# A change to a kernel

A Trainium2 kernel in raw Bass. Each change is traced through the code before it is run; then its result is given, and at the end why.

## The inputs

From the reference program:

~~~python
D_MODEL = 2048
BATCH = 1
SEQ = 256
DEPTH = 2
HEAD_DIM = 128
ATTN_HEADS = 12
ATTN_WIDTH = ATTN_HEADS * HEAD_DIM
DILATION_PATTERNS = ((128, 1), (512, 4), (2048, 16))
ATTN_BLOCK = 128
CONV_WIDTH = 1536
CONV_KERNEL = 3
RET_HEADS = 12
RET_HEAD_DIM = 128
RET_WIDTH = RET_HEADS * RET_HEAD_DIM
RET_CHUNK = 128
ROPE_BASE = 10000.0
NORM_EPS = 1e-6
IN_WIDTHS = (ATTN_WIDTH, ATTN_WIDTH, ATTN_WIDTH, ATTN_WIDTH,
             CONV_WIDTH, CONV_WIDTH, CONV_WIDTH, CONV_WIDTH,
             RET_WIDTH, RET_WIDTH, RET_WIDTH, RET_WIDTH,
             D_MODEL, D_MODEL, D_MODEL)
N_IN = sum(IN_WIDTHS)
kernel_name = "hybrid_dilated_conv_retention_gated_merge"
_drawn_inputs = setup_inputs
def setup_inputs(seed: int = 0) -> dict:
    key = jax.random.key(seed)
    ks = jax.random.split(key, 11)
    f32 = jnp.float32
    x = jax.random.normal(ks[0], (BATCH, SEQ, D_MODEL), f32)
    pre_norm_g = 1.0 + 0.1 * jax.random.normal(ks[1], (DEPTH, D_MODEL), f32)
    post_norm_g = 1.0 + 0.1 * jax.random.normal(ks[2], (DEPTH, D_MODEL), f32)
    w_in = jax.random.normal(ks[3], (DEPTH, D_MODEL, N_IN), f32) * (D_MODEL ** -0.5)
    conv_w = jax.random.normal(ks[4], (DEPTH, CONV_KERNEL, CONV_WIDTH), f32) * (CONV_KERNEL ** -0.5)
    conv_b = 0.02 * jax.random.normal(ks[5], (DEPTH, CONV_WIDTH), f32)
    w_branch_a = jax.random.normal(ks[6], (DEPTH, ATTN_WIDTH, D_MODEL), f32) * (ATTN_WIDTH ** -0.5)
    w_branch_c = jax.random.normal(ks[7], (DEPTH, CONV_WIDTH, D_MODEL), f32) * (CONV_WIDTH ** -0.5)
    w_branch_r = jax.random.normal(ks[8], (DEPTH, RET_WIDTH, D_MODEL), f32) * (RET_WIDTH ** -0.5)
    w_out = jax.random.normal(ks[9], (DEPTH, D_MODEL, D_MODEL), f32) * (D_MODEL ** -0.5)
    return {"x": x, "pre_norm_g": pre_norm_g, "post_norm_g": post_norm_g, "w_in": w_in,
            "conv_w": conv_w, "conv_b": conv_b, "w_branch_a": w_branch_a,
            "w_branch_c": w_branch_c, "w_branch_r": w_branch_r, "w_out": w_out}
def setup_inputs(seed=0):
    import zlib
    import numpy as np
    out = dict(_drawn_inputs(seed))
    spreads = {}
    factors = {'conv_b': 3.398}
    for name, (base, spread) in spreads.items():
        noise = np.random.default_rng([zlib.crc32(name.encode()), seed]).standard_normal(out[name].shape)
        drawn = base * np.exp(spread * noise) if base else spread * noise
        out[name] = __import__('jax').numpy.asarray(drawn.astype(out[name].dtype))
    for name, factor in factors.items():
        out[name] = (out[name] * factor).astype(out[name].dtype)
    return out
~~~

## The kernel

This version passes the check below. Parts that the changes do not touch are left out, as marked.

~~~python
import math
from contextlib import ExitStack
import numpy as np
import concourse.bass as bass
from concourse import mybir
F32 = mybir.dt.float32
F32R = mybir.dt.float32r
ALU = mybir.AluOpType
ACT = mybir.ActivationFunctionType
AX_X = mybir.AxisListType.X
P = 128
DEPTH = 2
D_MODEL = 2048
SEQ = 256
TILES = SEQ // P
WIDTH = 1536
# ... lines 17 to 20 left out
COLS = 512
HPB = COLS // P
GROUPS = WIDTH // COLS
OUT_BLOCKS = D_MODEL // COLS
KT = D_MODEL // P
# ... lines 26 to 32 stand in the diff
SECTION = {"attention": {"q": 0, "k": 1, "v": 2, "z": 3},
           "conv": {"u": 4, "b": 5, "c": 6, "z": 7},
           "retention": {"q": 8, "k": 9, "v": 10, "z": 11}}
ROLES = {"attention": "vqkz", "conv": "ucbz", "retention": "vqkz"}
GATES_AT = 12 * GROUPS
STEPS = {"attention": HPB + HPB // 2,
# ... lines 39 to 47 left out
for _name, _n in CONST_PARTS:
    CONST_AT[_name] = (CONST_COLS, CONST_COLS + _n)
    CONST_COLS += _n
PARAM_COLS = KT + 4 * KT_MIX
def layer_blocks():
    blocks = []
    for b, mixer in enumerate(MIXERS):
# ... lines 55 to 62 left out
    for j in range(OUT_BLOCKS):
        blocks.append(("w_out", COLS * j, KT, ("out", "", "", j)))
# ... lines 65 to 94 stand in the diff
X_HALVES = 2 * OUT_BLOCKS - 1
EARLY = SPLIT_SLOTS
LAST = NBLOCKS - 1
X_ORDER = ((0, 0), (0, 1), (1, 0), (1, 1), (0, 2), (1, 2), (0, 3), (1, 3))
XT_PARTS = ((0, 1), (1, 2)) + tuple((k, k + HALF) for k in range(HALF, KT, HALF))
# ... lines 100 to 116 stand in the diff
TURNS = ((0, 3), (3, 6), (6, 9), (9, 12), (12, 14), (14, 16))
def due(table, offset=0):
    out = {}
    for mixer, whats in table.items():
# ... lines 121 to 134 left out
DVE_DUE = due({
    "attention": pieces("q", 2 * B) + pieces("k", 3 * B) + [("scores", 4 * B), ("sums", 4 * B + 2)]
                 + pieces("probs", 4 * B + 3) + [("values", 5 * B + 3)] + pieces("z", 5 * B + 4) + [("out", 6 * B + 2)],
    "conv": pieces("prod", 2 * B) + [("conv0", 2 * B + 6), ("conv1", 2 * B + 7), ("conv2", 3 * B),
# ... lines 139 to 159 stand in the diff
        "attention": w_attention.rearrange("l (k p) n -> p (l k) n", p=P),
        "conv": w_conv.rearrange("l (k p) n -> p (l k) n", p=P),
# ... lines 162 to 166 left out
    with ExitStack() as ctx:
        def sb(name, shape, dt=F32):
            return ctx.enter_context(nc.sbuf_tensor(name, shape, dt))
        def sem(name):
            return ctx.enter_context(nc.semaphore(name))
        raw = sb("raw", [P, RAW_SLOTS, CHUNK * COLS])
        w_lead = sb("w_lead", [P, SPLIT_SLOTS, HALF * COLS], F32R)
        w_trail = sb("w_trail", [P, SPLIT_SLOTS, HALF * COLS], F32R)
        hT_lead = sb("hT_lead", [P, KT, SEQ], F32R)
        hT_trail = sb("hT_trail", [P, KT, SEQ], F32R)
        oT_lead = sb("oT_lead", [P, KT_MIX, SEQ], F32R)
# ... lines 178 to 193 stand in the diff
        exponent = sb("exponent", [P, 8])
        ps = [ctx.enter_context(nc.psum_tensor(f"ps{i}", [P, COLS], F32)) for i in range(8)]
# ... lines 196 to 199 left out
        gamma_q = const("gamma_q").rearrange("p (h t) -> p h t", t=TILES)
# ... lines 201 to 206 stand in the diff
            at = l * PARAM_COLS + KT + i * KT_MIX + ch
            return par_all[:, at:at + 1]
        def conv_bias(l, ch):
            return tap(l, 3, ch)
        x_ssq, x_sum, x_rstd = stat[:, 56:64], stat[:, 0:2], stat[:, 2:4]
# ... lines 212 to 218 left out
        raw_in = [sem(f"raw_in{i}") for i in range(RAW_SLOTS)]
        lead_ready = sem("lead_ready")
        trail_ready = sem("trail_ready")
        half_done = sem("half_done")
        evicted = [sem(f"evicted{i}") for i in range(2)]
        side_ready = sem("side_ready")
        drained = [sem(f"drained{i}") for i in range(SIDE_BANKS)]
# ... lines 226 to 236 left out
        zeroed = sem("zeroed")
        post_gain_in = sem("post_gain_in")
# ... lines 239 to 270 left out
        y_sum_ready = sem("y_sum_ready")
# ... lines 272 to 287 stand in the diff
            return evicted[n % 2], l * (TILES * NBLOCKS // 2) + TILES * (n // 2 + 1)
        def step_no(l, m):
            return l * SIDE_STEPS + m - X_STEPS
# ... lines 291 to 297 stand in the diff
            return drained[bank_no(l, m)], step_no(l, m) // SIDE_BANKS + 1
        def x_no(t, j):
            return X_ORDER.index((t, j))
        def x_added(l, t, j):
            return x_new[j], (l - 1) * TILES + t + 1
# ... lines 303 to 311 left out
        merged_tiles = count(merged_ready, 2 * TILES * OUT_BLOCKS)
        def turned(l, what, mixer, g):
            if what == "probs":
                return probs_turned, len(TURNS) * (l * GROUPS + g + 1)
            if what == "prod":
                return prod_turned, len(TURNS) * (l * GROUPS + g + 1)
            if what == "z":
# ... lines 319 to 324 stand in the diff
            return TILES * group_no[mixer, g] + t + 1
        def merge_lead_no(j, t):
            return TILES * 3 * GROUPS + TILES * j + t + 1
        def bank(n, t):
            return ps[2 * (n % 2) + t]
        def side(l, m):
            return ps[4 + bank_no(l, m)]
        def tok(t):
            return slice(t * P, (t + 1) * P)
# ... lines 334 to 343 left out
        def _(sp):
            def xT_load(part):
                a, b = XT_PARTS[part]
                if part in XT_BEHIND:
                    sp.wait_ge(xT_in[XT_BEHIND[part]], 16)
# ... lines 349 to 359 stand in the diff
                        if i > 0:
                            continue
                        cols = [BLOCKS[m][1] for m in range(PAIRED)]
# ... lines 363 to 370 left out
                    if l == 0 and i < PIECES:
# ... lines 372 to 374 left out
                        raw_load(l, name, tiles, col, c, HALF, CHUNK, i, raw_in[i])
                        continue
# ... lines 377 to 385 stand in the diff
                            sp.dma_start(gates[:, :, cols], x_rows[:, :, cols]).then_inc(residual_in[j], 16)
            for t in range(TILES):
                for j in range(OUT_BLOCKS):
                    if t == 0 or j % 2 == 0:
                        cols = slice(COLS * j, COLS * (j + 1))
# ... lines 391 to 394 left out
        def _(pool):
            def wait(semaphore, value):
                pool.wait_ge(semaphore, value)
                pool.sem_inc(pool_passed, 1)
            def rstd(src, mean_sem, mean_value, dst, width, n):
                pool.tensor_scalar(dst, src, 1.0 / width, EPS, ALU.mult, ALU.add).then_inc(mean_sem, 1)
# ... lines 401 to 410 stand in the diff
                for j in range(OUT_BLOCKS if l else 0):
                    cols = slice(COLS * j, COLS * (j + 1))
                    wait(*x_added(l, TILES - 1, j))
# ... lines 414 to 423 stand in the diff
                                       ALU.pow).then_inc(y_rstd_ready, 1)
            pool.wait_ge(residual_out, 16 * OUT_BLOCKS * (DEPTH - 1))
        @block.tensor
        def _(pe):
# ... lines 428 to 468 left out
            def wait_stationary(l, n, k, tiles):
# ... lines 470 to 475 left out
                elif kind == "branch" and j == 0 and k == 0:
                    done = TILES * GROUPS * (MIXERS.index(mixer) + 1)
                    pe.wait_ge(out_trail, l * (TILES * GROUPS * len(MIXERS)) + done)
                elif kind == "out" and j == 0 and k % HPB == 0 and k // HPB < MERGE_TURNED:
                    pe.wait_ge(merged_trail, TILES * (MERGE_TURNED * l + k // HPB + 1))
# ... lines 481 to 512 stand in the diff
                    last.then_inc(half_done, 1)
                elif h == HALVES - 1:
                    last.then_inc(early_done, 1)
            def x_step(l, t, j):
                pe.wait_ge(*x_added(l, t, j))
# ... lines 518 to 554 left out
                    x_step(l + 1, t, j)
# ... lines 556 to 565 stand in the diff
                if l == 0 and h < FINE:
                    for k in range(HALF):
                        cols = slice(k * COLS, (k + 1) * COLS)
# ... lines 569 to 575 stand in the diff
                if n == 0:
                    act.wait_ge(x_rstd_ready, l + 1)
                if kind == "mix":
                    copy_to = {("attention", "v"): v_sb, ("attention", "q"): q_sb, ("attention", "k"): k_sb,
                               ("conv", "u"): v_sb, ("conv", "b"): k_sb}.get((mixer, role))
                    if copy_to is not None:
# ... lines 582 to 585 left out
                        for t in range(TILES):
                            act.activation(copy_to[:, t, :], bank(n, t)[:, :], ACT.Copy,
                                           scale=x_rstd[:, t:t + 1]).then_inc(evicted[n % 2], 1)
                    elif role == "z":
                        act.wait_ge(*done_block(l, n))
# ... lines 591 to 596 stand in the diff
                        if l > 0:
                            act.wait_ge(residual_out, l * (16 * OUT_BLOCKS))
                    for t in range(TILES):
                        act.activation(gates[:, t, COLS * j:COLS * (j + 1)], bank(n, t)[:, :],
                                       ACT.Sigmoid, scale=x_rstd[:, t:t + 1]).then_inc(evicted[n % 2], 1)
                elif kind == "out":
# ... lines 603 to 608 stand in the diff
                               accum_out=y_ssq[t][:, j:j + 1]).then_inc(y_squared, 1)
            def lead_of_step(l, s, dst):
                act.wait_ge(*step_ready(l, s))
                act.activation(dst, heads4(side(l, s)[:, :]), ACT.Copy).then_inc(out_lead, 1)
# ... lines 613 to 654 left out
            for l in range(DEPTH):
# ... lines 656 to 661 left out
                else:
# ... lines 663 to 678 left out
                    x_lead_of(l, 0, 3)
# ... lines 680 to 690 stand in the diff
                        for t in range(TILES):
                            if l == 0:
# ... lines 693 to 698 stand in the diff
                    if h in EVICT_DUE:
                        evict(l, EVICT_DUE[h])
# ... lines 701 to 724 left out
            for j in range(1, OUT_BLOCKS, 2):
                cols = slice(COLS * j, COLS * (j + 1))
                act.wait_ge(*x_added(DEPTH, 1, j))
                act.dma_start(out_rows[:, 1, cols], gates[:, 1, cols]).then_inc(output_out, 16)
# ... lines 729 to 737 stand in the diff
                        if k < HALF - 1:
# ... lines 739 to 741 left out
                        dve.tensor_tensor(w_trail[:, s, cols], raw[:, i, part + k * COLS:part + (k + 1) * COLS],
                                          w_lead[:, s, cols].bitcast(F32),
# ... lines 744 to 751 stand in the diff
                for t in range(TILES):
                    src = bank(n, t)[:, :].rearrange("p (h s f) -> p h s f", h=HPB, s=2)
                    sin_part = work2[:, 1, :].rearrange("p (h s f) -> p h s f", h=HPB, s=2)
                    if t > 0:
                        dve.wait_ge(*rotated_tiles(l, TILES * (2 * g + "qk".index(role)) + t))
# ... lines 757 to 768 left out
            def evict(l, n):
# ... lines 770 to 780 left out
                elif kind == "mix" and mixer == "retention":
                    dve.wait_ge(*done_block(l, n))
                    for t in range(TILES):
                        gv = gamma_v[:, HPB * j:HPB * (j + 1), t].unsqueeze(2).to_broadcast((P, HPB, P))
                        dve.scalar_tensor_tensor(heads4(v_sb[:, t, :]), heads4(bank(n, t)[:, :]),
                                                 x_rstd[:, t:t + 1], gv, ALU.mult, ALU.mult).then_inc(evicted[n % 2], 1)
                elif kind == "mix" and role == "c":
                    dve.wait_ge(*moved_out(l, n - 1))
                    dve.wait_ge(*done_block(l, n))
# ... lines 790 to 799 stand in the diff
                        dve.tensor_tensor(dst[:, t, cols], bank(n, t)[:, :], gates[:, t, cols],
                                          ALU.mult).then_inc(evicted[n % 2], 1)
                    if b > 0:
                        dve.wait_ge(*moved_out(l, n))
# ... lines 804 to 924 left out
            def turn(l, what, mixer, g, piece):
                n0 = first_block(mixer, g)
                src = {"q": q_sb, "k": k_sb, "prod": q_sb, "z": z_sb, "probs": probs}[what]
                if what == "probs":
                    dst, done = probsT, probs_turned
                elif what == "prod":
# ... lines 931 to 936 stand in the diff
                        dve.wait_ge(out_trail, TILES * before)
                    if what == "probs":
                        dve.wait_ge(exp_ready, l * (HPB * GROUPS) + HPB * (g + 1))
# ... lines 940 to 961 left out
            def x_trail_of(l, t, j):
                m = x_no(t, j)
                dve.wait_ge(x_lead, (l - 1) * X_STEPS + (m + 1))
                for i in range(HPB):
                    k = HPB * j + i
                    last = dve.scalar_tensor_tensor(hT_trail[:, k, tok(t)], side(l, m)[:, head(i)],
# ... lines 968 to 981 stand in the diff
                dve.scalar_tensor_tensor(hT_trail[:, k, :], xT_sb[:, k, :], pre_gain(0, k),
                                         hT_lead[:, k, :].bitcast(F32), ALU.mult, ALU.subtract).then_inc(xT_trail, 1)
            def add_y(l, t, j):
                cols = slice(COLS * j, COLS * (j + 1))
# ... lines 986 to 990 left out
            for l in range(DEPTH):
# ... lines 992 to 998 left out
                else:
# ... lines 1000 to 1022 left out
                    split_trail(l, 5)
                    x_trail_of(l, 0, 3)
# ... lines 1025 to 1035 stand in the diff
                                          ALU.add).then_inc(x_sum_ready, 1)
                    if h in EVICT_DUE:
# ... lines 1038 to 1074 left out
    held = np.zeros((SEQ, SEQ))
# ... lines 1076 to 1084 left out
    half = P // 2
# ... lines 1086 to 1095 left out
def kernel(x, pre_norm_g, post_norm_g, w_in, conv_w, conv_b, w_branch_a, w_branch_c, w_branch_r, w_out):
# ... lines 1097 to 1102 left out
    arrays = {
# ... lines 1104 to 1107 left out
        "params": params.reshape(P, DEPTH * PARAM_COLS),
# ... lines 1109 to 1115 stand in the diff
    build(nc, *aps, out)
    result = run_bass_kernel_spmd(nc, [arrays], core_ids=[0])
    return result.results[0]["out"].reshape(1, SEQ, D_MODEL)
~~~

## The check

Each version is built for the chip and then run in the instruction-level simulator with its race detector on. The run must end, and the outputs must be finite and agree with the reference within bounds. A version can fail by a data race, a semaphore race, a deadlock, NaN or inf, wrong values, a read of memory that it has not written, or a refusal by the build. The simulator fills memory that was never written with NaN and refuses most reads of bytes that still belong to an earlier tile. The race detector takes semaphore waits and drains, with what follows from them, as order. Queue order serves between TensorE's matmuls and transposes, except in the row-tile case below; on another engine it does not order a compute instruction's write after an earlier compute instruction's read, whatever the distance. It also counts as data races, when nothing orders them, two engines on one PSUM bank and 32-partition quadrant, reads included; two matmuls from different row tiles of one tiling mode into one bank and quadrant; and two Pool instructions in which different Q7 cores both read or both write the same 16 partitions, the cores being counted from each operand's start partition. A wait on an engine's compute instruction covers its earlier compute instructions. Most reads of SBUF or PSUM bytes last written under another tensor's name are refused, padding included.

## Change 1, to the kernel above

~~~diff
--- before.py
+++ after.py
@@ -26,7 +26,7 @@
 KT_MIX = WIDTH // P
 CHUNK = 4
 HALF = 2
-RAW_SLOTS = 4
+RAW_SLOTS = 5
 SPLIT_SLOTS = 4
 SIDE_BANKS = 4
 MIXERS = ("attention", "conv", "retention")
@@ -65,30 +65,94 @@
     return blocks
 BLOCKS = layer_blocks()
 NBLOCKS = len(BLOCKS)
-FIRST_HALF = [0]
-for _b in BLOCKS:
-    FIRST_HALF.append(FIRST_HALF[-1] + _b[2] // HALF)
-HALVES = FIRST_HALF[-1]
-CHUNKS = HALVES * HALF // CHUNK
-BLOCK_OF = [n for n, _b in enumerate(BLOCKS) for _ in range(_b[2] // HALF)]
+PER_BLOCK_GROUP = len(ROLES["attention"])
+MIXER_BLOCKS = PER_BLOCK_GROUP * GROUPS + 2 * OUT_BLOCKS
+def first_block(mixer, g):
+    return MIXER_BLOCKS * MIXERS.index(mixer) + PER_BLOCK_GROUP * g
+PAIRS = [first_block(m, GROUPS) + 2 for m in MIXERS]
+PAIR_OF = {n + i: n for n in PAIRS for i in range(2)}
+PRODUCTS = {"p1": ((0, 0), None), "q5": ((0, 0), (1, 0)), "p6": ((0, 0), (1, 1)), "p7": ((1, 0), (1, 1)),
+            "q3": ((1, 1), None), "p2": ((0, 1), None), "q4": ((0, 0), (0, 1))}
+PAIR_ORDER = ("p1", 0, "q5", 0, "p6", 0, "p7", 0, "q3", 1, "p2", 1, "q4", 1, 1)
+PAIR_CHUNK_ORDER = ((0, 0), (1, 0), (0, 2), (1, 1), (0, 3), (1, 2), (0, 1), (1, 3))
+SUM_AFTER = {"q5": "p1", "p6": "q5", "p7": "p6", "q4": "p2"}
+def layer_units():
+    units, n = [], 0
+    while n < NBLOCKS:
+        if n in PAIRS:
+            at = [2 * CHUNK, 2 * CHUNK]
+            for step in PAIR_ORDER:
+                if step in PRODUCTS:
+                    units += [(step, n, part) for part in range(CHUNK // HALF)]
+                else:
+                    units.append(("half", n + step, at[step]))
+                    at[step] += HALF
+            n += 2
+        else:
+            units += [("half", n, k) for k in range(0, BLOCKS[n][2], HALF)]
+            n += 1
+    return units
+UNITS = layer_units()
+HALVES = len(UNITS)
+def touches(n, unit):
+    kind, m, _at = unit
+    return m == n if kind == "half" else n in (m, m + 1)
+FIRST_HALF = [min(h for h, u in enumerate(UNITS) if touches(n, u)) for n in range(NBLOCKS)] + [HALVES]
+LAST_HALF = [max(h for h, u in enumerate(UNITS) if touches(n, u)) for n in range(NBLOCKS)]
+UNIT_AT = {u: h for h, u in enumerate(UNITS)}
+FIRST_NORMAL = [min(h for h, u in enumerate(UNITS) if u[:2] == ("half", n)) for n in range(NBLOCKS)]
 PAIRED = 2
 PAIR_CHUNKS = PAIRED * KT // CHUNK
 CROSSED = PAIRED * CHUNK // HALF
 FINE = 3
-def chunk_of(l, h):
-    if l == 0 and h < CROSSED:
-        return h % PAIRED, h // PAIRED
-    return divmod(h, CHUNK // HALF)
 def place(l, h):
-    n = BLOCK_OF[h]
     if l > 0 or h >= PAIR_CHUNKS * CHUNK // HALF:
-        return n, HALF * (h - FIRST_HALF[n])
-    i, part = chunk_of(l, h)
-    return i % PAIRED, CHUNK * (i // PAIRED) + HALF * part
-CHUNK_LIST = [(n, c) for n, _b in enumerate(BLOCKS) for c in range(_b[2] // CHUNK)]
+        return UNITS[h]
+    i, part = (h % PAIRED, h // PAIRED) if h < CROSSED else divmod(h, CHUNK // HALF)
+    return "half", i % PAIRED, CHUNK * (i // PAIRED) + HALF * part
+def layer_chunks():
+    chunks, n = [], 0
+    while n < NBLOCKS:
+        if n in PAIRS:
+            chunks += [(n + i, c) for i, c in PAIR_CHUNK_ORDER]
+            n += 2
+        else:
+            chunks += [(n, c) for c in range(BLOCKS[n][2] // CHUNK)]
+            n += 1
+    return chunks
+CHUNK_LIST = layer_chunks()
+CHUNKS = len(CHUNK_LIST)
 PAIRED_LIST = [(i % PAIRED, i // PAIRED) for i in range(PAIR_CHUNKS)] + CHUNK_LIST[PAIR_CHUNKS:]
-PER_BLOCK_GROUP = len(ROLES["attention"])
-MIXER_BLOCKS = PER_BLOCK_GROUP * GROUPS + 2 * OUT_BLOCKS
+def chunk_list(l):
+    return CHUNK_LIST if l else PAIRED_LIST
+def chunk_and_part(l, h):
+    kind, n, at = place(l, h)
+    if kind == "half":
+        return chunk_list(l).index((n, at // CHUNK)), at % CHUNK // HALF
+    (i, c), _added = PRODUCTS[kind]
+    return CHUNK_LIST.index((n + i, c)), at
+def last_use():
+    uses = {}
+    for l in range(DEPTH):
+        for h in range(HALVES):
+            i, _part = chunk_and_part(l, h)
+            uses[l, i] = h
+            kind, n, at = place(l, h)
+            if kind in PRODUCTS and PRODUCTS[kind][1] is not None and at == 0:
+                i, c = PRODUCTS[kind][1]
+                uses[l, CHUNK_LIST.index((n + i, c))] = h
+    return uses
+LAST_USE = last_use()
+def raw_slots():
+    free_at, held, out = [None] * RAW_SLOTS, [0] * RAW_SLOTS, {}
+    for l in range(DEPTH):
+        for i in range(CHUNKS):
+            s = min(range(RAW_SLOTS), key=lambda s: (free_at[s] is not None, free_at[s] or (0, 0), s))
+            out[l, i] = s, held[s], free_at[s]
+            free_at[s] = l, LAST_USE[l, i]
+            held[s] += 1
+    return out
+SLOT_OF = raw_slots()
 AHEAD = SPLIT_SLOTS
 def split_before(j):
     return [0] if j == 0 else [2 * j - 1, 2 * j]
@@ -100,17 +164,17 @@
 XT_BEHIND = {2: 1, 3: 2}
 PIECES = 3
 WARM = 4
-def first_block(mixer, g):
-    return MIXER_BLOCKS * MIXERS.index(mixer) + PER_BLOCK_GROUP * g
+PAIR_STEPS = 2
 def step0(mixer, g):
     before = X_STEPS
     for m in MIXERS[:MIXERS.index(mixer)]:
-        before += GROUPS * STEPS[m]
+        before += GROUPS * STEPS[m] + PAIR_STEPS
     return before + g * STEPS[mixer]
-MERGE_STEP0 = step0("retention", GROUPS)
+def pair_step(n):
+    return step0(BLOCKS[n][3][1], GROUPS)
+MERGE_STEP0 = step0("retention", GROUPS) + PAIR_STEPS
 SIDE_STEPS = MERGE_STEP0 + MERGE_STEPS
 assert NBLOCKS % 2 == 0
-assert HALVES % SPLIT_SLOTS == 0 and CHUNKS % RAW_SLOTS == 0
 B = KT // HALF
 SQ = 32
 QUADS = P // SQ
@@ -139,21 +203,27 @@
              ("gate", 4 * B)] + pieces("z", 4 * B + 1) + [("product", 4 * B + 6), ("out", 4 * B + 7)],
     "retention": pieces("q", 2 * B) + pieces("k", 3 * B) + [("scores", 3 * B + 7), ("values", 4 * B + 3),
                   ("norm", 4 * B + 4), ("gate", 4 * B + 5)] + pieces("z", 4 * B + 6) + [("out", 5 * B + 4)]}, AHEAD)
-EVICT_DUE = {FIRST_HALF[n + 1] - 1 + AHEAD: n for n in range(NBLOCKS - 1)}
+EVICT_DUE = {LAST_HALF[n] + AHEAD: n for n in range(NBLOCKS - 1)}
 VALUES_LATE = 4
 for _n in [first_block("attention", g) for g in range(1, GROUPS)] + [first_block("conv", 0)]:
-    EVICT_DUE[FIRST_HALF[_n + 1] - 1 + AHEAD + VALUES_LATE] = EVICT_DUE.pop(FIRST_HALF[_n + 1] - 1 + AHEAD)
+    EVICT_DUE[LAST_HALF[_n] + AHEAD + VALUES_LATE] = EVICT_DUE.pop(LAST_HALF[_n] + AHEAD)
 SQUARES_FROM = B + 3
 X_AFTER = {5: (0, 1), 6: (2, 3)}
-EVICT_DUE[SQUARES_FROM + OUT_BLOCKS + 2] = EVICT_DUE.pop(FIRST_HALF[1] - 1 + AHEAD)
+EVICT_DUE[SQUARES_FROM + OUT_BLOCKS + 2] = EVICT_DUE.pop(LAST_HALF[0] + AHEAD)
 MERGE_BLOCK0 = first_block("retention", GROUPS) + OUT_BLOCKS
-MERGE_AT = [FIRST_HALF[MERGE_BLOCK0 + j + 1] for j in range(OUT_BLOCKS)]
+MERGE_AT = [LAST_HALF[MERGE_BLOCK0 + j] + 1 for j in range(OUT_BLOCKS)]
 MERGE_DUE = {MERGE_AT[j] + 2: j for j in range(MERGE_TURNED, OUT_BLOCKS)}
 MERGE_DRAIN_DUE = {h + AHEAD: j for h, j in MERGE_DUE.items()}
 MERGE_TURN_DUE = {MERGE_AT[j] + i + AHEAD: (j, i) for j in range(MERGE_TURNED) for i in range(len(TURNS))}
 MERGE_LEAD_DUE = {MERGE_AT[j] + len(TURNS) + AHEAD: j for j in range(MERGE_TURNED)}
 MERGE_TRAIL_DUE = {h + 1: j for h, j in MERGE_LEAD_DUE.items()}
 RESIDUAL_DUE = FIRST_HALF[MERGE_BLOCK0 + OUT_BLOCKS] + AHEAD + 1
+FORMS = {"p6": 0, "q3": 1, "p7": 2, "q5": 3}
+FORM_STEPS = ("whole", "sums", "lead", "trail")
+FORMS_FROM = 2 * B
+PAIR_COPY_DUE = {UNIT_AT[kind, n, 1] + AHEAD: (kind, n) for n in PAIRS for kind in ("p1", "p6", "p7")}
+PAIR_REST_DUE = {UNIT_AT[kind, n, 1] + AHEAD + 1: (kind, n) for n in PAIRS for kind in ("p6", "p7")}
+SUM_DUE = {UNIT_AT[before, n, 1]: (kind, n) for n in PAIRS for kind, before in SUM_AFTER.items()}
 def build(nc, x, xT, w_in, w_attention, w_conv, w_retention, w_out, post_g, params, consts, out):
     weights = {
         "w_in": w_in.rearrange("l (k p) n -> p (l k) n", p=P),
@@ -178,16 +248,18 @@
         oT_trail = sb("oT_trail", [P, KT_MIX, SEQ], F32R)
         merged = sb("merged", [P, TILES, D_MODEL])
         gates = sb("gates", [P, TILES, D_MODEL])
-        post_gain = sb("post_gain", [P, D_MODEL])
-        v_sb = sb("v_sb", [P, TILES, COLS])
-        q_sb = sb("q_sb", [P, TILES, COLS])
+        vq_sb = sb("vq_sb", [P, 2, TILES, COLS])
+        v_sb, q_sb = vq_sb[:, 0], vq_sb[:, 1]
+        post_gain = vq_sb[:, :, :, :].rearrange("p a t c -> p (a t c)")
         k_sb = sb("k_sb", [P, TILES, COLS])
         z_sb = sb("z_sb", [P, TILES, COLS])
         qT = sb("qT", [P, HPB, SEQ])
         kT = sb("kT", [P, HPB, SEQ])
-        prodT = sb("prodT", [P, HPB, 2 + SEQ])
         probs = sb("probs", [P, HPB, 3 * P])
         probsT = sb("probsT", [P, HPB, 3 * P])
+        prodT = probsT[:, :, 0:2 + SEQ]
+        sh_lead = sb("sh_lead", [P, len(FORMS), CHUNK, P], F32R)
+        sh_trail = sb("sh_trail", [P, len(FORMS), CHUNK, P], F32R)
         par_all = sb("par_all", [P, DEPTH * PARAM_COLS])
         cst = sb("cst", [P, CONST_COLS])
         stat = sb("stat", [P, 80])
@@ -201,6 +273,7 @@
         gamma_v = const("gamma_v").rearrange("p (h t) -> p h t", t=TILES)
         rope = {n: const(n).rearrange("p (t f) -> p t f", t=TILES) for n in ("cos", "sin", "neg_sin")}
         xT_sb = merged[:, :, :].rearrange("p t c -> p (t c)").rearrange("p (k s) -> p k s", s=SEQ)
+        forms = merged[:, 0, :].rearrange("p (f k s) -> p f k s", f=len(FORMS), k=CHUNK)
         def pre_gain(l, k):
             return par_all[:, l * PARAM_COLS + k:l * PARAM_COLS + k + 1]
         def tap(l, i, ch):
@@ -272,16 +345,28 @@
         y_rstd_ready = sem("y_rstd_ready")
         residual_out = sem("residual_out")
         output_out = sem("output_out")
+        summed = sem("summed")
+        form_summed = sem("form_summed")
+        form_lead = sem("form_lead")
+        form_trail = sem("form_trail")
+        pair_copied = sem("pair_copied")
+        pair_rest = sem("pair_rest")
+        gate_ready = sem("gate_ready")
         sp_passed = sem("sp_passed")
         pool_passed = sem("pool_passed")
         def chunk_landed(l, i):
-            return raw_in[i % RAW_SLOTS], l * (16 * CHUNKS // RAW_SLOTS) + 16 * (i // RAW_SLOTS + 1)
+            slot, before, _free = SLOT_OF[l, i]
+            return raw_in[slot], 16 * (before + 1)
+        def split_done(l, h):
+            return trail_ready, l * HALVES + h + 1
         def done_half(l, h):
             return half_done, l * HALVES + (SPLIT_SLOTS + h + 1)
         def done_block(l, n):
             if l == 0 and n < PAIRED:
-                return done_half(l, max(h for h in range(FIRST_HALF[PAIRED]) if place(l, h)[0] == n))
-            return done_half(l, FIRST_HALF[n + 1] - 1)
+                return done_half(l, max(h for h in range(FIRST_HALF[PAIRED]) if place(l, h)[1] == n))
+            return done_half(l, LAST_HALF[n])
+        def done_product(l, kind, n):
+            return done_half(l, UNIT_AT[kind, n, CHUNK // HALF - 1])
         def moved_out(l, n):
             return evicted[n % 2], l * (TILES * NBLOCKS // 2) + TILES * (n // 2 + 2)
         def bank_free(l, n):
@@ -291,7 +376,8 @@
         def bank_no(l, m):
             return step_no(l, m) % SIDE_BANKS
         def step_ready(l, m):
-            return side_ready, step_no(l, m) + 1
+            pairs = l * len(PAIRS) + sum(pair_step(n) < m for n in PAIRS)
+            return side_ready, step_no(l, m) + 1 - PAIR_STEPS * pairs
         def step_drained(l, m):
             return drained[bank_no(l, m)], step_no(l, m) // SIDE_BANKS + 2
         def side_bank_free(l, m):
@@ -319,6 +405,8 @@
                 return z_turned, len(TURNS) * (l * 3 * GROUPS + group_no[mixer, g] + 1)
             i = GROUPS * (mixer == "retention") + g
             return {"q": q_turned, "k": k_turned}[what], len(TURNS) * (l * 2 * GROUPS + i + 1)
+        def pair_no(l, n):
+            return l * len(PAIRS) + PAIRS.index(n)
         def merge_step(j, t):
             return MERGE_STEP0 + TILES * (j - MERGE_TURNED) + t
         def lead_no(mixer, g, t):
@@ -349,11 +437,11 @@
                 sp.dma_start(xT_sb[:, a:b, :], xT[:, a:b, :]).then_inc(xT_in[part], 16)
             def raw_load(l, name, tiles, col, c, a, b, i, done):
                 sp.dma_start(
-                    raw[:, i % RAW_SLOTS, a * COLS:b * COLS].rearrange("p (k n) -> p k n", k=b - a),
+                    raw[:, SLOT_OF[l, i][0], a * COLS:b * COLS].rearrange("p (k n) -> p k n", k=b - a),
                     weights[name][:, l * tiles + c * CHUNK + a:l * tiles + c * CHUNK + b, col:col + COLS],
                 ).then_inc(done, 16)
             for l in range(DEPTH):
-                for i, (n, c) in enumerate(CHUNK_LIST if l else PAIRED_LIST):
+                for i, (n, c) in enumerate(chunk_list(l)):
                     name, col, tiles, _what = BLOCKS[n]
                     with_x = l == 0 and n == 0
                     if l == 0 and i < PAIRED:
@@ -377,9 +465,13 @@
                     if with_x:
                         xT_load(2 * c + 1)
                         xT_load(2 * c + 2)
-                    sp.wait_ge(trail_ready, l * HALVES + (2 * i + 2) + (l == 0 and i == RAW_SLOTS))
+                    slot, _before, free_at = SLOT_OF[l, i]
+                    if free_at is not None:
+                        sp.wait_ge(*split_done(*free_at))
+                    elif i >= PIECES + 1:
+                        sp.wait_ge(*split_done(0, PIECES - 1))
                     sp.sem_inc(sp_passed, 1)
-                    raw_load(l, name, tiles, col, c, 0, CHUNK, i, raw_in[i % RAW_SLOTS])
+                    raw_load(l, name, tiles, col, c, 0, CHUNK, i, raw_in[slot])
                     if l == 0 and i in X_AFTER:
                         for j in X_AFTER[i]:
                             cols = slice(COLS * j, COLS * (j + 1))
@@ -401,10 +493,9 @@
                 pool.wait_ge(mean_sem, mean_value)
                 return pool.tensor_tensor(dst, dst, exponent[:, 0:n], ALU.pow)
             pool.memset(exponent[:, :], -0.5).then_inc(zeroed, 1)
-            pool.memset(prodT[:, :, 0:2], 0.0).then_inc(zeroed, 1)
             for t in range(TILES):
                 pool.memset(y_ssq[t][:, OUT_BLOCKS:], EPS).then_inc(zeroed, 1)
-            pool.wait_ge(zeroed, 2 + TILES)
+            pool.wait_ge(zeroed, 1 + TILES)
             pool.wait_ge(half_done, SPLIT_SLOTS + 6)
             pool.dma_start(cst[:, :], consts).then_inc(tables_in, 16)
             for l in range(DEPTH):
@@ -414,10 +505,10 @@
                     pool.dma_start(out_rows[:, :, cols], gates[:, :, cols]).then_inc(residual_out, 16)
                 wait(x_sum_ready, l + 1)
                 rstd(x_sum, x_mean, l + 1, x_rstd, D_MODEL, 2).then_inc(x_rstd_ready, 1)
-                pool.dma_start(post_gain[:, :], post_g[l:l + 1, :].to_broadcast((P, D_MODEL))).then_inc(post_gain_in, 16)
                 for g in range(GROUPS):
                     wait(o_ssq_ready, l * GROUPS + (g + 1))
                     rstd(o_ssq, o_mean, l * GROUPS + (g + 1), o_rstd, P, 8).then_inc(o_rstd_ready, 1)
+                pool.dma_start(post_gain, post_g[l:l + 1, :].to_broadcast((P, D_MODEL))).then_inc(post_gain_in, 16)
                 for t in range(TILES):
                     wait(y_sum_ready, TILES * l + t + 1)
                     pool.tensor_tensor(y_rstd[:, t:t + 1], y_sum[:, t:t + 1], exponent[:, 0:1],
@@ -481,32 +572,73 @@
                 elif kind == "out" and j == 0 and k % HPB == 0:
                     for t in range(TILES):
                         pe.wait_ge(*step_drained(l, merge_step(k // HPB, t)))
+            def product(l, h, what, n, part):
+                slot = (l * HALVES + h) % SPLIT_SLOTS
+                shared, again = pair_step(n), False
+                if part == 0:
+                    if what == "p1":
+                        pe.wait_ge(*side_bank_free(l, shared))
+                    elif what == "q5":
+                        pe.wait_ge(*side_bank_free(l, shared + 1))
+                        pe.wait_ge(form_trail, TILES * (l + 1))
+                    elif what in ("p6", "p7"):
+                        pe.wait_ge(pair_copied, 2 * pair_no(l, n) + 1 + (what == "p7"))
+                    elif what == "q3":
+                        pe.wait_ge(*bank_free(l, n + 1))
+                pe.wait_ge(*split_done(l, h))
+                if what in ("p1", "p6", "p7"):
+                    acc, again = side(l, shared), what != "p1"
+                elif what == "q5":
+                    acc = side(l, shared + 1)
+                else:
+                    acc = {"q3": bank(n + 1, 0), "p2": bank(n, 0), "q4": bank(n, 1)}[what]
+                for i in range(HALF):
+                    k = HALF * part + i
+                    if what in FORMS:
+                        lead, trail = sh_lead[:, FORMS[what], k, :], sh_trail[:, FORMS[what], k, :]
+                    else:
+                        k_of, t = {"p1": (k, 0), "p2": (CHUNK + k, 0), "q4": (CHUNK + k, 1)}[what]
+                        lead, trail = hT_lead[:, k_of, tok(t)], hT_trail[:, k_of, tok(t)]
+                    wl = w_lead[:, slot, i * COLS:(i + 1) * COLS]
+                    wt = w_trail[:, slot, i * COLS:(i + 1) * COLS]
+                    opens = k == 0 and what in ("p1", "q5", "q3")
+                    closes = k == CHUNK - 1 and what != "q3"
+                    pe.matmul(acc[:, :], lead, wl, start=opens, stop=False, skip_group_check=again)
+                    pe.matmul(acc[:, :], lead, wt, start=False, stop=False, skip_group_check=again)
+                    last = pe.matmul(acc[:, :], trail, wl, start=False, stop=closes, skip_group_check=again)
+                last.then_inc(half_done, 1)
             def multiply(l, h, tiles=(0, 1), amid=None):
-                n, k0 = place(l, h)
+                what, n, k0 = place(l, h)
+                if what in PRODUCTS:
+                    product(l, h, what, n, k0)
+                    return
                 kind = BLOCKS[n][3][0]
                 lead, trail = (oT_lead, oT_trail) if kind == "branch" else (hT_lead, hT_trail)
-                slot = h % SPLIT_SLOTS
+                slot = (l * HALVES + h) % SPLIT_SLOTS
+                first = UNITS.index(("half", n, k0)) == FIRST_NORMAL[n]
+                begun = n in PAIR_OF and n != PAIR_OF[n]
                 wait_stationary(l, n, k0, tiles)
-                if k0 == 0 and tiles[0] == 0:
+                if first and not begun and tiles[0] == 0:
                     pe.wait_ge(*bank_free(l, n))
                 if l == 0 and h < FINE:
                     pe.wait_ge(first_trail, h + 1)
                 else:
-                    pe.wait_ge(trail_ready, l * HALVES + (2 * RAW_SLOTS + h + 1))
+                    pe.wait_ge(*split_done(l, h))
                 for i in range(HALF):
                     if l == 0 and (n == 0 or h < FINE) and i > 0:
                         if n == 0:
                             wait_stationary(l, n, k0 + i, tiles)
-                        pe.wait_ge(trail_ready, 2 * RAW_SLOTS + h + 1)
+                        pe.wait_ge(*split_done(l, h))
                     k = k0 + i
                     wl = w_lead[:, slot, i * COLS:(i + 1) * COLS]
                     wt = w_trail[:, slot, i * COLS:(i + 1) * COLS]
                     for t in tiles:
                         acc = bank(n, t)[:, :]
-                        pe.matmul(acc, lead[:, k, tok(t)], wl, start=(k == 0), stop=False)
+                        opens = first and i == 0 and not (begun and t == 0)
+                        closes = k == BLOCKS[n][2] - 1 and (n not in PAIR_OF or begun)
+                        pe.matmul(acc, lead[:, k, tok(t)], wl, start=opens, stop=False)
                         pe.matmul(acc, lead[:, k, tok(t)], wt, start=False, stop=False)
-                        last = pe.matmul(acc, trail[:, k, tok(t)], wl, start=False,
-                                         stop=(k == BLOCKS[n][2] - 1))
+                        last = pe.matmul(acc, trail[:, k, tok(t)], wl, start=False, stop=closes)
                     if amid is not None and i == 0:
                         x_step(*amid)
                 if tiles[-1] == TILES - 1:
@@ -556,10 +688,13 @@
         @block.scalar
         def _(act):
             def split_lead(l, h):
-                i, part = chunk_of(l, h)
+                what, n, _at = place(l, h)
+                i, part = chunk_and_part(l, h)
                 part = part * HALF * COLS
                 if l == 0 and part == 0 and 0 < i < PIECES:
                     act.wait_ge(lead_half_in[i], 16)
+                elif what in SUM_AFTER and part == 0:
+                    act.wait_ge(summed, len(SUM_AFTER) * pair_no(l, n) + list(SUM_AFTER).index(what) + 1)
                 elif part == 0 or (l == 0 and i < PIECES):
                     act.wait_ge(*chunk_landed(l, i))
                 act.wait_ge(half_done, l * HALVES + (h + 1))
@@ -569,7 +704,7 @@
                         act.activation(w_lead[:, h, cols], raw[:, i, part + k * COLS:part + (k + 1) * COLS],
                                        ACT.Copy).then_inc(lead_ready if k == HALF - 1 else first_lead, 1)
                     return
-                act.activation(w_lead[:, h % SPLIT_SLOTS, :], raw[:, i % RAW_SLOTS, part:part + HALF * COLS],
+                act.activation(w_lead[:, (l * HALVES + h) % SPLIT_SLOTS, :], raw[:, SLOT_OF[l, i][0], part:part + HALF * COLS],
                                ACT.Copy).then_inc(lead_ready, 1)
             def evict(l, n):
                 kind, mixer, role, j = BLOCKS[n][3]
@@ -591,6 +726,12 @@
                         for t in range(TILES):
                             act.activation(z_sb[:, t, :], bank(n, t)[:, :], ACT.Sigmoid,
                                            scale=x_rstd[:, t:t + 1]).then_inc(sig_ready, 1)
+                elif kind == "gate" and n in PAIR_OF:
+                    act.wait_ge(*moved_out(l, n))
+                    for t in range(TILES):
+                        cols = slice(COLS * j, COLS * (j + 1))
+                        act.activation(gates[:, t, cols], gates[:, t, cols], ACT.Sigmoid,
+                                       scale=x_rstd[:, t:t + 1]).then_inc(gate_ready, 1)
                 elif kind == "gate":
                     act.wait_ge(*done_block(l, n))
                     if mixer == MIXERS[0] and j == 0:
@@ -603,6 +744,22 @@
                     act.wait_ge(*done_block(l, n))
                     for t in range(TILES):
                         square_y(l, n, t)
+            def pair_copy(l, what, n):
+                mixer, j = BLOCKS[n][3][1], BLOCKS[n][3][3]
+                t, col = {"p1": (0, j), "p6": (0, j + 1), "p7": (1, j)}[what]
+                act.wait_ge(*done_product(l, what, n))
+                if what == "p1" and mixer != MIXERS[0]:
+                    act.wait_ge(*merged_tiles(l, TILES * (OUT_BLOCKS * (MIXERS.index(mixer) - 1) + j + 2)))
+                dst = gates[:, t, COLS * col:COLS * (col + 1)]
+                copied = act.activation(dst, side(l, pair_step(n))[:, :], ACT.Copy)
+                if what == "p7":
+                    copied.then_inc(drained[bank_no(l, pair_step(n))], 1)
+                else:
+                    copied.then_inc(pair_copied, 1)
+            def form_lead_of(l):
+                act.wait_ge(form_summed, 5 * (l + 1))
+                for t in range(TILES):
+                    act.activation(sh_lead[:, 2 * t:2 * t + 2], forms[:, 2 * t:2 * t + 2], ACT.Copy).then_inc(form_lead, 1)
             def square_y(l, n, t):
                 j = BLOCKS[n][3][3]
                 act.activation(z_sb[:, t, :], bank(n, t)[:, :], ACT.Square, scale=D_MODEL ** -0.5,
@@ -680,11 +837,15 @@
                     split_lead(l, 6)
                     x_lead_of(l, 1, 3)
                 for h in range(X_HALVES if l else 1, HALVES + AHEAD):
-                    if l == 0 and h < FIRST_HALF[PAIRED] and place(l, h)[0] == 0:
-                        for k in range(place(l, h)[1], place(l, h)[1] + HALF):
+                    if l == 0 and h < FIRST_HALF[PAIRED] and place(l, h)[1] == 0:
+                        for k in range(place(l, h)[2], place(l, h)[2] + HALF):
                             xT_lead_of(k)
+                    if h in PAIR_COPY_DUE:
+                        pair_copy(l, *PAIR_COPY_DUE[h])
                     if h < HALVES:
                         split_lead(l, h)
+                    if h == FORMS_FROM + FORM_STEPS.index("lead"):
+                        form_lead_of(l)
                     if 0 <= h - SQUARES_FROM < OUT_BLOCKS:
                         j = h - SQUARES_FROM
                         cols = slice(COLS * j, COLS * (j + 1))
@@ -693,6 +854,8 @@
                                 act.wait_ge(residual_in[j], 16)
                             else:
                                 act.wait_ge(*x_added(l, TILES - 1, j))
+                                if j == 1:
+                                    act.wait_ge(*x_added(l, TILES - 1, OUT_BLOCKS - 1))
                             c = OUT_BLOCKS * t + j
                             act.activation((v_sb, q_sb, k_sb, z_sb)[j][:, t, :], gates[:, t, cols], ACT.Square,
                                            accum_out=x_ssq[:, c:c + 1]).then_inc(x_squared, 1)
@@ -729,9 +892,9 @@
         @block.vector
         def _(dve):
             def split_trail(l, h):
-                i, part = chunk_of(l, h)
+                i, part = chunk_and_part(l, h)
                 part = part * HALF * COLS
-                s = h % SPLIT_SLOTS
+                s = (l * HALVES + h) % SPLIT_SLOTS
                 if l == 0 and h < FINE:
                     for k in range(HALF):
                         cols = slice(k * COLS, (k + 1) * COLS)
@@ -744,8 +907,50 @@
                                           ALU.subtract).then_inc(trail_ready if k == HALF - 1 else first_trail, 1)
                     return
                 dve.wait_ge(lead_ready, l * HALVES + (h + 1))
-                dve.tensor_tensor(w_trail[:, s, :], raw[:, i % RAW_SLOTS, part:part + HALF * COLS],
+                dve.tensor_tensor(w_trail[:, s, :], raw[:, SLOT_OF[l, i][0], part:part + HALF * COLS],
                                   w_lead[:, s, :].bitcast(F32), ALU.subtract).then_inc(trail_ready, 1)
+            def chunk_sum(l, what, n):
+                into, added = [CHUNK_LIST.index((n + i, c)) for i, c in PRODUCTS[what]]
+                dst = raw[:, SLOT_OF[l, into][0], :]
+                dve.wait_ge(*split_done(l, UNIT_AT[SUM_AFTER[what], n, CHUNK // HALF - 1]))
+                dve.wait_ge(*chunk_landed(l, into))
+                dve.wait_ge(*chunk_landed(l, added))
+                dve.tensor_tensor(dst, dst, raw[:, SLOT_OF[l, added][0], :], ALU.add).then_inc(summed, 1)
+            def pair_rest_of(l, what, n):
+                j, shared = BLOCKS[n][3][3], pair_step(n)
+                t, col = {"p6": (0, j + 1), "p7": (1, j)}[what]
+                if what == "p6":
+                    dve.wait_ge(*done_product(l, "q5", n))
+                    dve.wait_ge(pair_copied, 2 * pair_no(l, n) + 2)
+                else:
+                    dve.wait_ge(*step_drained(l, shared))
+                rest = dve.tensor_tensor(gates[:, t, COLS * (j + 1):COLS * (j + 2)], side(l, shared + 1)[:, :],
+                                         gates[:, t, COLS * col:COLS * (col + 1)], ALU.subtract)
+                if what == "p6":
+                    rest.then_inc(pair_rest, 1)
+                else:
+                    rest.then_inc(drained[bank_no(l, shared + 1)], 1)
+            def form_work(l, what):
+                f11, f12, f21, f22 = [forms[:, f] for f in range(len(FORMS))]
+                if what == "whole":
+                    for t in range(TILES):
+                        k = slice(0, 2 * CHUNK)
+                        dve.tensor_tensor(forms[:, 2 * t:2 * t + 2].rearrange("p f k s -> p (f k) s"),
+                                          hT_lead[:, k, tok(t)].bitcast(F32), hT_trail[:, k, tok(t)].bitcast(F32),
+                                          ALU.add).then_inc(form_summed, 1)
+                elif what == "sums":
+                    dve.wait_ge(form_summed, 5 * l + 2)
+                    dve.tensor_tensor(f22, f21, f22, ALU.subtract).then_inc(form_summed, 1)
+                    dve.tensor_tensor(f21, f11, f21, ALU.subtract)
+                    dve.wait_ge(form_summed, 5 * l + 3)
+                    dve.tensor_tensor(f11, f22, f11, ALU.subtract).then_inc(form_summed, 1)
+                    dve.wait_ge(form_summed, 5 * l + 4)
+                    dve.tensor_tensor(f12, f12, f11, ALU.add).then_inc(form_summed, 1)
+                elif what == "trail":
+                    for t in range(TILES):
+                        dve.wait_ge(form_lead, TILES * l + t + 1)
+                        dve.tensor_tensor(sh_trail[:, 2 * t:2 * t + 2], forms[:, 2 * t:2 * t + 2],
+                                          sh_lead[:, 2 * t:2 * t + 2].bitcast(F32), ALU.subtract).then_inc(form_trail, 1)
             def rotate(l, n, g, role):
                 dst = q_sb if role == "q" else k_sb
                 dve.wait_ge(*done_block(l, n))
@@ -790,10 +995,25 @@
                     for t in range(TILES):
                         dve.scalar_tensor_tensor(q_sb[:, t, :], bank(n, t)[:, :], x_rstd[:, t:t + 1],
                                                  v_sb[:, t, :], ALU.mult, ALU.mult).then_inc(evicted[n % 2], 1)
+                elif kind == "gate" and n in PAIR_OF:
+                    dve.wait_ge(*done_block(l, n))
+                    if n == PAIR_OF[n]:
+                        dve.wait_ge(pair_copied, 2 * pair_no(l, n) + 2)
+                    else:
+                        dve.wait_ge(pair_rest, pair_no(l, n - 1) + 1)
+                    dve.wait_ge(*step_drained(l, pair_step(n) + (n != PAIR_OF[n])))
+                    cols = slice(COLS * j, COLS * (j + 1))
+                    for t in range(TILES):
+                        dve.tensor_tensor(gates[:, t, cols], bank(n, t)[:, :], gates[:, t, cols],
+                                          ALU.add).then_inc(evicted[n % 2], 1)
                 elif kind == "branch":
                     b = MIXERS.index(mixer)
                     cols = slice(COLS * j, COLS * (j + 1))
-                    dve.wait_ge(*moved_out(l, n - OUT_BLOCKS))
+                    gate = n - OUT_BLOCKS
+                    if gate in PAIR_OF:
+                        dve.wait_ge(gate_ready, TILES * (2 * pair_no(l, PAIR_OF[gate]) + gate - PAIR_OF[gate] + 1))
+                    else:
+                        dve.wait_ge(*moved_out(l, gate))
                     dve.wait_ge(*done_block(l, n))
                     for t in range(TILES):
                         dst = merged if b == 0 else gates
@@ -931,6 +1151,8 @@
                     dst, done = prodT[:, :, 2:], prod_turned
                 else:
                     dst, done = {"q": (qT, q_turned), "k": (kT, k_turned), "z": (zT(mixer), z_turned)}[what]
+                if what == "prod" and piece == 0 and g == 0:
+                    dve.memset(prodT[:, :, 0:2], 0.0)
                 if piece == 0:
                     before = l * 3 * GROUPS + group_no[mixer, 0 if what == "q" else g]
                     if before > 0:
@@ -968,14 +1190,13 @@
                                                     pre_gain(l, k), hT_lead[:, k, tok(t)].bitcast(F32),
                                                     ALU.mult, ALU.subtract)
                 last.then_inc(drained[bank_no(l, m)], 1)
-            dve.sem_inc(trail_ready, 2 * RAW_SLOTS)
             dve.sem_inc(half_done, SPLIT_SLOTS)
             for e in evicted:
                 dve.sem_inc(e, TILES)
             for d in drained:
                 dve.sem_inc(d, 1)
             dve.memset(kT[:, 0, :], 0.0).then_inc(cleared, 1)
-            dve.wait_ge(zeroed, 2 + TILES)
+            dve.wait_ge(zeroed, 1 + TILES)
             dve.wait_ge(params_in, 16)
             def xT_trail_of(k):
                 dve.wait_ge(xT_lead, k + 1)
@@ -1025,11 +1246,17 @@
                     split_trail(l, 6)
                     x_trail_of(l, 1, 3)
                 for h in range(X_HALVES if l else 1, HALVES + AHEAD):
-                    if l == 0 and h < FIRST_HALF[PAIRED] and place(l, h)[0] == 0:
-                        for k in range(place(l, h)[1], place(l, h)[1] + HALF):
+                    if l == 0 and h < FIRST_HALF[PAIRED] and place(l, h)[1] == 0:
+                        for k in range(place(l, h)[2], place(l, h)[2] + HALF):
                             xT_trail_of(k)
                     if h < HALVES:
                         split_trail(l, h)
+                    if h in SUM_DUE:
+                        chunk_sum(l, *SUM_DUE[h])
+                    if h in PAIR_REST_DUE:
+                        pair_rest_of(l, *PAIR_REST_DUE[h])
+                    if 0 <= h - FORMS_FROM < len(FORM_STEPS):
+                        form_work(l, FORM_STEPS[h - FORMS_FROM])
                     if h == SQUARES_FROM + OUT_BLOCKS:
                         dve.wait_ge(x_squared, l * X_STEPS + X_STEPS)
                         dve.tensor_reduce(x_sum, x_ssq.rearrange("p (t j) -> p t j", t=TILES), AX_X,
@@ -1109,7 +1336,7 @@
         "constants": constants(),
     }
     arrays = {k: np.ascontiguousarray(v) for k, v in arrays.items()}
-    nc = bacc.Bacc("TRN2", target_bir_lowering=False, num_devices=1)
+    nc = bacc.Bacc("TRN2", target_bir_lowering=False, num_devices=1, dynamic_dma_scratch_size=4096)
     aps = [nc.dram_tensor(k, v.shape, mybir.dt.from_np(v.dtype), kind="ExternalInput").ap()
            for k, v in arrays.items()]
     out = nc.dram_tensor("out", (SEQ, D_MODEL), F32, kind="ExternalOutput").ap()
~~~

### Trace

1. Hunks in order.
- `RAW_SLOTS` 4 to 5: `raw`, `raw_in`.
- Unit lists, `PAIRS`, `PRODUCTS`, `LAST_USE`, `SLOT_OF`: the order of halves and the raw slots.
- `PAIR_STEPS`, `step0`, `pair_step`: two extra side steps per mixer.
- `EVICT_DUE`, `PAIR_COPY_DUE`, `PAIR_REST_DUE`, `SUM_DUE`: due tables; `FORMS`: each product's index in `sh_lead`, `sh_trail`.
- Tensors: `vq_sb` holds `v_sb`, `q_sb`, `post_gain`; `prodT` is a view of `probsT`; new `sh_lead`, `sh_trail`; `forms` is a view of `merged[:, 0]`.
- New semaphores `summed`, `form_*`, `pair_*`, `gate_ready`; `split_done` without the old offset.
- SP: slot waits by last use. Pool: `prodT` memset gone, `post_gain` load later.
- PE: `product`, new start/stop flags.
- ACT: `pair_copy`, `form_lead_of`, gate sigmoid in place.
- DVE: `chunk_sum`, `pair_rest_of`, `form_work`, pair eviction, `prodT` memset.
- `dynamic_dma_scratch_size=4096`.

2. Space, per partition in bytes. `raw` grows by 4·512·4 = 8192. `sh_lead` and `sh_trail` are 4·4·128·4 = 8192 each. Removed: `post_gain` 8192 and `prodT` 4·258·4 = 4128. Net growth is 8192 + 16384 − 8192 − 4128 = 12256. The Trainium skill gives 16 KiB as the descriptor scratch; 4096 in its place frees 12288, which covers the growth by 32 bytes. Whether alignment consumes those bytes is not printed, but nothing shows an overflow.

3. Raw slots. Five loads at layer 0 take slots 0 to 4 with `free_at` None. Load i=4 takes `elif i >= PIECES + 1` and waits `split_done(0, 2)`, value 3, a throttle only. Load 5 takes the slot with the smallest last use and waits `split_done(*free_at)`. The chunk added in a sum is also recorded with `uses[...] = h` of the summed unit, and that unit's trail split follows `chunk_sum` on DVE, through `summed`, ACT's lead and `lead_ready`. So a refill waits for the sum's read as well.

4. Does `chunk_sum` overwrite raw bytes that are still being split? It writes `dst` after `dve.wait_ge(*split_done(l, UNIT_AT[SUM_AFTER[what], n, CHUNK // HALF - 1]))`, which covers DVE's own earlier trail split and, through `lead_ready`, ACT's lead split. Both landed waits are present. ACT's next lead waits `summed`. Per pair there are 4 sums, as in `len(SUM_AFTER)`. Closed by those waits.

5. `forms` over `merged[:, 0]` at layer 0. `xT_sb` k = 0..7 occupies the same 2048 columns. "whole" runs at h = `FORMS_FROM` = 16, after `split_trail(0, 16)`, which waits for `lead_ready` 17. ACT's `split_lead(0, 16)` waits `half_done` 17, and with the initial 4 that means unit 12 is finished. Units 0 to 12 include block 0's products of k 0..7, for which PE had to wait on the activation splits. Thus the earlier reads of `xT_sb`, and the writes of `hT_lead`/`hT_trail` for k 0..7, are ordered before "whole".

6. "sums" at h = 17. With A11, A12, A21, A22 in f11..f22, layer 0:
- op a: after `form_summed` ≥ 2, `dve.tensor_tensor(f22, f21, f22, ALU.subtract).then_inc(form_summed, 1)` reads f21, f22 and writes f22; value 3.
- op b: `dve.tensor_tensor(f21, f11, f21, ALU.subtract)` reads f11, f21 and writes f21; no wait before, no increment.
- op c: after ≥ 3, writes f11 from f22 and f11; value 4.
- op d: after ≥ 4, writes f12 from f12 and f11; value 5.

Are the reads of a and b finished before the writes of b and c?

7. Op a reads f21, 512 fp32 columns of `merged[:, 0]`, on all 128 partitions. Op b writes those very bytes. Nothing stands between the two calls: no `wait_ge`, no drain. Both are VectorE instructions, and the check's detector gives queue order there no force for a write after an earlier read. The Trainium skill describes a pipeline flush after each VectorE op but says that it is a start gap and no visibility fence, and that unsynchronised neighbours on that engine are unsafe in the read-after-write case. It offers nothing that the detector would count as order for this pair.

8. Op c's wait at `5*l + 3` is met by op a's increment, since op b has none. Op c writes f11, which op b reads. A wait on a covers what preceded a, but b comes after it. So the read of f11 in b and the write in c are a second unordered pair. Op d's wait for 4 comes from c and covers b as well, so f21 is complete before `form_lead_of`, which waits for 5. The final count 2 + 3 = 5 matches `5 * (l + 1)`, so there is no deadlock here.

9. Could another line order a before b indirectly? `form_work(l, "sums")` is one branch of consecutive statements; the loop inserts `split_trail` only ahead of the whole call. So step 7 stands, and it recurs at layer 1.

10. `sh_lead`, `sh_trail`: ACT waits 5, writes two halves; DVE waits `form_lead` per half; PE waits `form_trail` 2(l+1) at q5, before any use of the forms. Overwriting at layer 1 is long after the retention products.

11. `prodT` zeros: the memset at g = 0 sits before the `out_trail` wait. DVE has by then run the last attention group's "out" work, due well before conv's "prod", and that work depends on PE's values products that read `probsT`. Later `prod_turned` increments cover the memset. No failure is visible.

12. `post_gain` over `v_sb`/`q_sb`: the load is issued after the third `o_ssq_ready`; the retention reads of q and v for scores and values precede the norm. The gate's operands are in left-out lines. At layer 1, ACT has run all X steps up to `x_lead_of(l, 1, 3)` before it squares into `v_sb`, so all `x_added` values are in.

13. Pair banks. p1 opens the side bank, p6 and p7 add after `pair_copied`; `pair_rest_of` for p7 waits `step_drained` of the shared step. Pair evictions wait one drain each and `done_block`, and ACT's in-place sigmoid waits `moved_out`. These waits fit their counts.

14. Weighing. The pairs a/b on f21 and b/c on f11 are unordered on every schedule and are reached at h = 17 of layer 0, before any pair product runs. In-order execution would likely give the right numbers, so the forecast is that the detector stops this version with a data race on `forms` in `merged`.

Verdict before the run: it fails with a data race (chance of passing: 10 in 100).

### Result

The version deadlocked.

~~~text
DeadlockException: Deadlock detected!
simulate(): machine quiescent with 34 timeline(s) still parked — deadlock:
  core 0 I-1555: parked on SemWait { wait: SyncWait { sync_type: semaphore, id: 168, ant_name: Some("o_ssq_ready"), wait_mode: sem_ge_imm, wait_value: Some(1), wait_reg: None }, receive_overhead_ns: 8 }
  core 0 I-15855: parked on SemWait { wait: SyncWait { sync_type: semaphore, id: 173, ant_name: Some("merged_ready"), wait_mode: sem_ge_imm, wait_value: Some(8), wait_reg: None }, receive_overhead_ns: 8 }
  core 0 I-19309: parked on SemWait { wait: SyncWait { sync_type: semaphore, id: 105, ant_name: Some("lead_ready"), wait_mode: sem_ge_imm, wait_value: Some(276), wait_reg: None }, receive_overhead_ns: 7 }
  core 0 I-476: parked on SemWait { wait: SyncWait { sync_type: semaphore, id: 106, ant_name: Some("trail_ready"), wait_mode: sem_ge_imm, wait_value: Some(276), wait_reg: None }, receive_overhead_ns: 0 }
  core 0 I-5250: parked on SemWait { wait: SyncWait { sync_type: semaphore, id: 106, ant_name: Some("trail_ready"), wait_mode: sem_ge_imm, wait_value: Some(276), wait_reg: None }, receive_overhead_ns: 29 }
[cut]
~~~

## Trying a fix

In the printed part, ACT waits for `merged_ready` 8, DVE for `lead_ready` 276, SP and PE for `trail_ready` 276. Conv's pair begins at unit 158 + 96 + 16 = 270, so `pair_copy` of "p1" runs at h = 275, before `split_lead(0, 275)`. Its count is TILES * (OUT_BLOCKS * 0 + 2 + 2) = 8. But `merged_ready` has 16 steps per layer, likely none for attention: 8 means conv's own branch blocks, which need these gates. Retention would wait for its own 16 likewise. A repair can count the previous mixer: 8 for retention, none for conv, where `done_product` already follows DVE splits issued after attention's branch evictions. The unordered pairs of steps 7 and 8 get waits too.

~~~diff
--- before.py
+++ after.py
@@ -749,6 +749,6 @@
                 t, col = {"p1": (0, j), "p6": (0, j + 1), "p7": (1, j)}[what]
                 act.wait_ge(*done_product(l, what, n))
-                if what == "p1" and mixer != MIXERS[0]:
-                    act.wait_ge(*merged_tiles(l, TILES * (OUT_BLOCKS * (MIXERS.index(mixer) - 1) + j + 2)))
+                if what == "p1" and MIXERS.index(mixer) > 1:
+                    act.wait_ge(*merged_tiles(l, TILES * (OUT_BLOCKS * (MIXERS.index(mixer) - 2) + j + 2)))
                 dst = gates[:, t, COLS * col:COLS * (col + 1)]
                 copied = act.activation(dst, side(l, pair_step(n))[:, :], ACT.Copy)
@@ -758,5 +758,5 @@
                     copied.then_inc(pair_copied, 1)
             def form_lead_of(l):
-                act.wait_ge(form_summed, 5 * (l + 1))
+                act.wait_ge(form_summed, 6 * (l + 1))
                 for t in range(TILES):
                     act.activation(sh_lead[:, 2 * t:2 * t + 2], forms[:, 2 * t:2 * t + 2], ACT.Copy).then_inc(form_lead, 1)
@@ -940,10 +940,11 @@
                                           ALU.add).then_inc(form_summed, 1)
                 elif what == "sums":
-                    dve.wait_ge(form_summed, 5 * l + 2)
+                    dve.wait_ge(form_summed, 6 * l + 2)
                     dve.tensor_tensor(f22, f21, f22, ALU.subtract).then_inc(form_summed, 1)
-                    dve.tensor_tensor(f21, f11, f21, ALU.subtract)
-                    dve.wait_ge(form_summed, 5 * l + 3)
+                    dve.wait_ge(form_summed, 6 * l + 3)
+                    dve.tensor_tensor(f21, f11, f21, ALU.subtract).then_inc(form_summed, 1)
+                    dve.wait_ge(form_summed, 6 * l + 4)
                     dve.tensor_tensor(f11, f22, f11, ALU.subtract).then_inc(form_summed, 1)
-                    dve.wait_ge(form_summed, 5 * l + 4)
+                    dve.wait_ge(form_summed, 6 * l + 5)
                     dve.tensor_tensor(f12, f12, f11, ALU.add).then_inc(form_summed, 1)
                 elif what == "trail":
~~~

ACT passes conv's "p1" without the circular wait, and retention waits for 8, which conv's branch blocks supply long before unit 428. In "sums" each subtraction now waits for the one before, and six increments per layer match `6 * (l + 1)`. The remaining risk lies in what the run has not yet reached: the retention pair, `post_gain` over `v_sb` and `q_sb`, and layer 1 with its shifted split slots. The printed waits for those appear sufficient, so passing is somewhat likelier than not. Chance of passing: 66 in 100.

The patched version passed the check.

The pass confirms that the circular wait was the deadlock; the patched version was not run on a chip. It cures the fault and keeps the change. That attention adds nothing to `merged_ready` was a guess at left-out lines. The deadlock supports it: attention's last branch eviction is due at h = 161, and the count had not reached 8 at h = 275. The added waits in "sums" follow the check's rule that VectorE's queue does not order a write after an earlier read, but no run reported a race there.

## Why change 1 failed

A count serves as a wait only if increments independent of the waiting engine's later work can reach it. `merged_tiles` has a period of 2 · 2 · 4 = 16, two mixers' worth, and attention's printed eviction increments `evicted`. Before the change a gate eviction needed no such wait: `done_block` already followed later DVE splits. A chip would hang too: the Trainium skill's "Debugging Trainium Hangs" names unsatisfiable semaphore waits as a cause.

The trace in hindsight. Step 13 closed the pair banks with "These waits fit their counts" without evaluating the new p1 wait. It checked `pair_copied`, the drains and `moved_out`, but never asked who raises `merged_ready`. The period `2 * TILES * OUT_BLOCKS` and the attention eviction's `.then_inc(evicted[n % 2], 1)`, followed by `if b > 0:`, were printed, though the increment of `merged_ready` itself is in left-out lines, and `PAIR_COPY_DUE` placed the wait before the conv branches.

Steps 7, 8, 9 and 14 predicted a race between neighbouring `form_work` operations on f21 and f11. That code runs at h = 17, far before 275, and the failing run reported no race. The patched version puts a wait between them, so its pass does not show that the race was there. Step 14's forecast that the detector would stop the version was not borne out, and whether the chip is safe there without the wait was not tested.

The build went through, so the tensors that step 2 counted fit; the exact margin was not reported.

To carry over. When a change adds a wait on a counting semaphore, list which blocks increment it, compute the value for each caller, and check that enough increments to reach it come from units that do not themselves depend on the waiting engine's later work.
